# A change to a kernel

A Trainium2 kernel in Tile. Each change is traced through the code before it is run; then its result is given, and at the end why.

## The inputs

From the reference program:

~~~python
D_MODEL = 2048
BATCH = 1
SEQ = 256
DEPTH = 1
DEC_BATCH = 8
DEC_SEQ = 4
PAST_LEN = 2048
PAGE_SIZE = 128
D_CONV = D_MODEL // 2
CONV_A_WIDTH = 3
N_HEADS = 8
HEAD_DIM = 128
D_GDN = N_HEADS * HEAD_DIM
GDN_CONV_WIDTH = 4
CHUNK = 64
D_FF = 4 * D_MODEL
ALPHA = (2 * DEPTH) ** 0.25
BETA_INIT = (8 * DEPTH) ** -0.25
LN_EPS = 1e-5
NORM_EPS = 1e-6
SPLITS = (D_CONV, D_CONV, D_CONV, D_GDN, D_GDN, D_GDN, D_GDN, N_HEADS, N_HEADS, D_MODEL, D_MODEL)
D_PROJ = sum(SPLITS)
kernel_name = 'hybrid_shortconv_gdn_deepnorm_step'
_drawn_inputs = setup_inputs
def setup_inputs(seed: int = 0) -> dict:
    key = jax.random.key(seed)
    ks = jax.random.split(key, 24)
    f32 = jnp.float32
    nrm = lambda k, shape, s: jax.random.normal(k, shape, f32) * s
    col_scale = jnp.concatenate([
        jnp.ones((2 * D_CONV,), f32), jnp.full((D_CONV,), BETA_INIT, f32),
        jnp.ones((2 * D_GDN,), f32), jnp.full((D_GDN,), BETA_INIT, f32),
        jnp.ones((D_GDN + 2 * N_HEADS + 2 * D_MODEL,), f32)])
    dt = jnp.exp(jax.random.uniform(ks[5], (DEPTH, N_HEADS), f32, np.log(1e-3), np.log(1e-1)))
    return {
        'x_prompt': nrm(ks[0], (BATCH, SEQ, D_MODEL), 1.0),
        'x_sample': nrm(ks[1], (DEC_BATCH, DEC_SEQ, D_MODEL), 1.0),
        'state_conv_a': nrm(ks[2], (DEPTH, DEC_BATCH, CONV_A_WIDTH - 1, D_CONV), 1.0),
        'state_gdn_conv': nrm(ks[3], (DEPTH, DEC_BATCH, GDN_CONV_WIDTH - 1, 3 * D_GDN), 1.0),
        'state_gdn': nrm(ks[4], (DEPTH, DEC_BATCH, N_HEADS, HEAD_DIM, HEAD_DIM), 0.1),
        'w_in': nrm(ks[6], (DEPTH, D_MODEL, D_PROJ), D_MODEL ** -0.5) * col_scale,
        'conv_a_w': nrm(ks[7], (DEPTH, CONV_A_WIDTH, D_CONV), CONV_A_WIDTH ** -0.5),
        'gdn_conv_w': nrm(ks[8], (DEPTH, GDN_CONV_WIDTH, 3 * D_GDN), GDN_CONV_WIDTH ** -0.5),
        'a_log': jnp.log(jax.random.uniform(ks[9], (DEPTH, N_HEADS), f32, 1.0, 16.0)),
        'dt_bias': dt + jnp.log(-jnp.expm1(-dt)),
        'gdn_norm_w': 1.0 + nrm(ks[10], (DEPTH, HEAD_DIM), 0.02),
        'w_a_out': nrm(ks[11], (DEPTH, D_CONV, D_MODEL), BETA_INIT * D_CONV ** -0.5),
        'w_b_out': nrm(ks[12], (DEPTH, D_GDN, D_MODEL), BETA_INIT * D_GDN ** -0.5),
        'w_o': nrm(ks[13], (DEPTH, D_MODEL, D_MODEL), BETA_INIT * D_MODEL ** -0.5),
        'ln1_g': 1.0 + nrm(ks[14], (DEPTH, D_MODEL), 0.02),
        'ln1_b': nrm(ks[15], (DEPTH, D_MODEL), 0.02),
        'w_up': nrm(ks[16], (DEPTH, D_MODEL, D_FF), BETA_INIT * D_MODEL ** -0.5),
        'w_down': nrm(ks[17], (DEPTH, D_FF, D_MODEL), BETA_INIT * D_FF ** -0.5),
        'ln2_g': 1.0 + nrm(ks[18], (DEPTH, D_MODEL), 0.02),
        'ln2_b': nrm(ks[19], (DEPTH, D_MODEL), 0.02),
    }
def setup_inputs(seed=0):
    import zlib
    import numpy as np
    out = dict(_drawn_inputs(seed))
    spreads = {}
    factors = {'gdn_norm_w': 32.5, 'ln1_g': 7.372, 'ln1_b': 7.294, 'ln2_g': 8.091, 'ln2_b': 8.28}
    for name, (base, spread) in spreads.items():
        noise = np.random.default_rng([zlib.crc32(name.encode()), seed]).standard_normal(out[name].shape)
        drawn = base * np.exp(spread * noise) if base else spread * noise
        out[name] = __import__('jax').numpy.asarray(drawn.astype(out[name].dtype))
    for name, factor in factors.items():
        out[name] = (out[name] * factor).astype(out[name].dtype)
    return out
~~~

## The kernel

This version passes the check below. Parts that the changes do not touch are left out, as marked.

~~~python
from contextlib import ExitStack
import numpy as np
import concourse.bass as bass
import concourse.tile as tile
from concourse import mybir
from concourse._compat import with_exitstack
F32 = mybir.dt.float32
F32R = mybir.dt.float32r
I32 = mybir.dt.int32
AF = mybir.ActivationFunctionType
ALU = mybir.AluOpType
PSUM = bass.MemoryType.PSUM
P = 128
# ... lines 14 to 28 left out
KB = 4
AHEAD = 3
def _constants():
    k = np.arange(P)[:, None]
    m = np.arange(P)[None, :]
    f = {}
    f["ident"] = k == m
# ... lines 36 to 50 stand in the diff
    f["lcums"] = inb & (ks <= mt)
    f["lrems"] = inb & (ks > mt)
    f["lsp"] = ks == mt
    same = k // 4 == m // 4
    f["l4"] = same & (k <= m)
    f["mbias4"] = np.where(same & (k <= m), 0.0, -1e30)
    f["mask1s"] = same & (k % 2 == 0) & (m == k + 1)
    f["sel"] = (k // 32) == (np.arange(8)[None, :] % 4)
    f["bm3"] = (ks >= 0) & (ks // 4 == np.arange(8)[None, :])
    f["bmask"] = (k % 32) // 4 == np.arange(8)[None, :]
    f["hmask"] = (k // 64) == np.arange(2)[None, :]
    f["nlow"] = -np.concatenate([k // 64 == 1, (k // 32) % 2 == 1], 1).astype(np.float32)
    offs, cols, o = {}, [], 0
    f["sel96"] = (m >= 96) & (k % 32 == m - 96)
# ... lines 65 to 71 stand in the diff
            offs["early" if n == early[0] else "late"] = o
        a = np.broadcast_to(np.asarray(a, np.float32), (P, a.shape[1]))
        offs[n] = (o, o + a.shape[1])
        o += a.shape[1]
        cols.append(a)
# ... lines 77 to 84 stand in the diff
        io[n] = (o, o + a.shape[1])
        o += a.shape[1]
        cols.append(np.asarray(a, np.int32))
    im = np.ascontiguousarray(np.concatenate(cols, 1), dtype=np.int32)
    return fm, offs, im, io
CF, CF_AT, CI, CI_AT = _constants()
@with_exitstack
def hybrid_kernel(ctx: ExitStack, tc: tile.TileContext, A):
    nc = tc.nc
    ctx.enter_context(tc.manual_schedule())
    def pool(name, bufs=1, **kw):
        return ctx.enter_context(tc.tile_pool(name=name, bufs=bufs, **kw))
    cp = pool("cp")
    wp = pool("wp", 4)
    xp = pool("xp")
# ... lines 100 to 105 stand in the diff
        return f"{s}{counter[0]}"
    def gtile():
        n = nm("g")
        return gp.tile([P, 512], F32, tag="g", name=n)
    def bc(ap, n):
        sh = list(ap.shape)
        return ap.unsqueeze(len(sh)).to_broadcast(sh + [n])
    def bmid(ap, n):
        sh = list(ap.shape)
        return ap.unsqueeze(1).to_broadcast([sh[0], n] + sh[1:])
    act, dve, pe, gps, sp = nc.scalar, nc.vector, nc.tensor, nc.gpsimd, nc.sync
    def tt(out, a, b, op):
        dve.tensor_tensor(out=out, in0=a, in1=b, op=op)
    def stt(out, a, s, b, o0, o1):
        dve.scalar_tensor_tensor(out=out, in0=a, scalar=s, in1=b, op0=o0, op1=o1)
    MUL, ADD, SUB, MIN, MAX = ALU.mult, ALU.add, ALU.subtract, ALU.min, ALU.max
# ... lines 122 to 133 left out
    def load(i, steps=(), between=()):
# ... lines 135 to 137 left out
        t = wp.tile([P, KB, GW], F32, tag="raw", name=nm("raw"))
# ... lines 139 to 142 left out
        for step in steps or (kb,):
            sp.dma_start(dst[:, k:k + step], src[:, k:k + step])
# ... lines 145 to 148 left out
    def split_hi(i, step=KB):
        if i < len(blocks):
            his[i] = wp.tile([P, KB, GW], F32R, tag="hi", name=nm("hi"))
            for k in range(0, KB, step):
                act.copy(his[i][:, k:k + step], raw[i][:, k:k + step])
    def split_lo(i, step=KB):
        if i < len(blocks):
            los[i] = wp.tile([P, KB, GW], F32R, tag="lo", name=nm("lo"))
            r = raw[i] if blocks[i][0].get("by_token") else raw.pop(i)
            for k in range(0, KB, step):
                tt(los[i][:, k:k + step], r[:, k:k + step], his[i][:, k:k + step], SUB)
    def matmuls(i):
# ... lines 161 to 164 left out
        if first:
            for m in members:
                m["ps"] = acp.tile([P, 2, 512], F32, tag="acc", name=nm("acc"))
# ... lines 168 to 190 left out
    NE, NL = CF_AT["early"], CF_AT["late"]
    cf = cp.tile([P, NE], F32, name="cf")
    ci = cp.tile([P, CI.shape[1]], I32, name="ci")
# ... lines 194 to 196 left out
    def cst(n):
        a, b = CF_AT[n]
        if a >= NL:
            return ph["late"][:, a - NL:b - NL]
        return cf[:, a:b] if a < NE else cfe[:, a - NE:b - NE]
    def msk(n):
        a, b = CI_AT[n]
        return ci[:, a:b]
    ident = cst("ident")
    ones = cst("ones")
    xh = xp.tile([P, KT, NT], F32R, tag="XH", name="xh")
    xl = xp.tile([P, KT, NT], F32R, tag="XL", name="xl")
    hw = cp.tile([P, 24, 28], F32, name="hw")
    hwa = cp.tile([P, 8, 19], F32, name="hwa")
    lnp = cp.tile([P, 33], F32, name="lnp")
# ... lines 212 to 218 stand in the diff
    acts_x = lambda: (xh, xl)
    hooks = {}
    def conv_evac(sec, G, p):
        def piece(t):
            hh = 2 * p + t
            ti = sec * 8 + 4 * G + hh
# ... lines 225 to 263 left out
    for G in range(2):
# ... lines 265 to 272 left out
    def h_evac(p):
        def f(ps):
            hs = gd["pool"].tile([P, 2, NT], F32, tag="hs", name=nm("hs"))
# ... lines 276 to 278 left out
    def gc_evac(p):
        def f(ps):
# ... lines 281 to 283 left out
            if p == 0:
                gps.memset(pc[:, :, 0:2], 0.0)
# ... lines 286 to 316 left out
    def z_evac(p):
        def f(ps):
            sz = gd["pool"].tile([P, 2, NT], F32, tag="hs", name=nm("sz"))
# ... lines 320 to 328 left out
    def sig_evac(ps):
        sg = ph["pool"].tile([P, 2, NT], F32, tag="sg", name=nm("sg"), bufs=2)
# ... lines 331 to 336 left out
    def yb_evac(p):
        def f(ps):
# ... lines 339 to 342 left out
            t = ph["pool"].tile([P, 2, NT], F32, tag="yt", name=nm("yt"), bufs=2)
# ... lines 344 to 346 left out
            tt(ph["ml"][:, s, :], t, ph["mh"][:, s, :], SUB)
# ... lines 348 to 354 left out
    def wo_evac(p):
        q = slice(2 * p, 2 * p + 2)
        def resid(ps):
            pl = ph["pool"]
            if p == 0:
                ph["dl"] = pl.tile([P, KT, NX], F32R, tag="R3", name="dl")
                ph["dh"] = pl.tile([P, KT, NX], F32R, tag="R4", name="dh")
# ... lines 362 to 366 left out
                act.copy(hmr, ones)
                act.copy(dh[:, :, NT:NX], gbc)
                tt(dl[:, :, NT:NX], gbc, dh[:, :, NT:NX], SUB)
            ph["s"] = pl.tile([P, 2, NT], F32, tag="yt", name=nm("s"), bufs=2)
# ... lines 371 to 373 left out
            if p:
                tt(dd, dd, bmid(ph["c"], 2), SUB)
# ... lines 376 to 378 left out
        def shift(ps):
            cps = gtile()
# ... lines 381 to 383 left out
            tt(dd, dd, bmid(ph["c"], 2), SUB)
        def scaled(ps):
            dd, qa, da = ph["s"], ph["qa"], ph["da"]
            sd = ph["pool"].tile([P, 2, NT], F32, tag="sg", name=nm("sd"), bufs=2)
# ... lines 388 to 391 left out
            tt(ph["dl"][:, q, 0:NT], sd, ph["dh"][:, q, 0:NT], SUB)
        def sums(ps):
# ... lines 394 to 397 left out
            else:
                s2 = ph["pool"].tile([P, 2, NT], F32, tag="sg", name=nm("sq"), bufs=2)
# ... lines 400 to 412 left out
    def high_low(src, tag):
        t = ph["pool"].tile([P, 2, NT], F32R, tag=tag, name=nm("hl"), bufs=2)
        act.copy(t[:, 0], src)
        tt(t[:, 1], src, t[:, 0], SUB)
        return t
    def row_sums(out, hl):
        for u in range(2):
            pe.matmul(out, hmr, hl[:, u], start=(u == 0), stop=(u == 1))
# ... lines 421 to 425 left out
    def norms(ps):
        s1, s2 = gtile(), gtile()
        for t, u in ((s1, "dahl"), (s2, "qahl")):
            row_sums(t[:, 0:NT], ph[u])
        dm, va, av, nb = ph["ln"]
        act.mul(dm, s1[:, 0:NT], INV_D)
        tt(va, dm, dm, MUL)
        stt(va, s2[:, 0:NT], INV_D, va, MUL, SUB)
        act.activation(va, va, AF.Sqrt, bias=epsc[:, 0:1])
        dve.reciprocal(out=av, in_=va)
        stt(nb, dm, -1.0, av, MUL, MUL)
        ph["acc"] = ph["pool"].tile([P, KT, NT], F32, tag="R1", name="acc")
    def normal(p):
        tl = {}
        q = slice(2 * p, 2 * p + 2)
        def f():
            _, _, av, nb = ph["ln"]
            t = ph["pool"].tile([P, 2, NT], F32, tag="yt", name=nm("x1"), bufs=2)
            tt(t, ph["dh"][:, q, 0:NT], ph["dl"][:, q, 0:NT], ADD)
            tt(t, t, bmid(av, 2), MUL)
            for u in range(2):
                k = 2 * p + u
                stt(t[:, u, :], nb, lnp[:, k:k + 1], t[:, u, :], MUL, ADD)
# ... lines 449 to 455 left out
        def f3():
            t, h = tl["t"], ph["dh"][:, q, 0:NT]
            act.copy(h, t)
            tt(ph["dl"][:, q, 0:NT], t, h, SUB)
# ... lines 460 to 462 left out
    def up_evac(c, p):
        tl = {}
        def f(ps):
            pl = ph["pool"]
            _, _, av, nb = ph["ln"]
            if p == 0:
                ph["hh"] = xp.tile([P, KT, NT], F32R, tag="XH", name=nm("hh"))
                ph["hl"] = xp.tile([P, KT, NT], F32R, tag="XL", name=nm("hl"))
            s = slice(2 * p, 2 * p + 2)
            r = pl.tile([P, 2, NT], F32, tag="sg", name=nm("r"), bufs=2)
            q = pl.tile([P, 2, NT], F32, tag="yt", name=nm("r2"), bufs=2)
# ... lines 474 to 478 left out
            w = pl.tile([P, 2, 2], F32, tag="w2", name=nm("w2"), bufs=2)
            act.copy(w, ps[:, :, NT:NX])
            tt(q, ps[:, :, 0:NT], bmid(av, 2), MUL)
            for u in range(2):
                stt(q[:, u, :], nb, w[:, u, 0:1], q[:, u, :], MUL, ADD)
                act.activation(r[:, u, :], q[:, u, :], AF.Relu, bias=w[:, u, 1:2])
            tt(q, r, r, MUL)
        def f2(ps):
            s = slice(2 * p, 2 * p + 2)
            act.copy(ph["hh"][:, s, :], tl["q"])
            tt(ph["hl"][:, s, :], tl["q"], ph["hh"][:, s, :], SUB)
# ... lines 490 to 508 left out
    def tail_consts():
        g3 = ph["pool"].tile([P, KT, NT], F32, tag="R2", name="g3").rearrange("p k t -> p (k t)")
        ph["g2"], ph["b2"], ph["late"] = g3[:, 0:D], g3[:, D:2 * D], g3[:, 2 * D:2 * D + CF.shape[1] - NL]
        gps.dma_start(ph["g2"], A["ln2_g"].to_broadcast([P, D]))
        gps.dma_start(ph["b2"], A["ln2_b"].to_broadcast([P, D]))
        gps.dma_start(ph["late"], A["cf"][:, NL:])
    def tail_tiles():
        pl = ph["pool"]
        g4 = pl.tile([P, D + 512], F32R, tag="R4", name="g4")
        ph["m5"], ph["st5"] = g4[0:6, 0:D], [g4[0:6, D + P * b:D + P * b + P] for b in range(2)]
        r5 = pl.tile([P, KT * NX], F32, tag="R3", name="r5")
# ... lines 520 to 528 left out
        sp.dma_start(r5[0:3, 0:D], A["ln2_g"].to_broadcast([3, D]))
        sp.dma_start(r5[3:6, 0:D], A["ln2_b"].to_broadcast([3, D]))
        sp.dma_start(ph["g2f"], A["ln2_g"].rearrange("o (k p) -> p (o k)", p=P))
        for t, n in (("gs", "ln2_g"), ("bs", "ln2_b")):
            ph[t] = pl.tile([P, 2, NT], F32, tag="sg", name=t, bufs=2).rearrange("p a t -> p (a t)")[:, 0:512]
            for j in range(4):
                gps.dma_start(ph[t][32 * j:32 * j + 32], A[n][:, 512 * j:512 * j + 512].to_broadcast([32, 512]))
        gps.memset(ph["sm"][:, 11:12], 1.0)
        gps.memset(ph["fin"][:, 0, 0:1], 12.0 * P)
        gps.memset(ph["fin"][:, 1, 0:1], 14.0 * P)
    def tail_rows(n):
# ... lines 540 to 543 left out
        tt(lo, raw_, m5, SUB)
        dve.tensor_scalar(out=m5, in0=m5, scalar1=cst("rowhi")[0:6, 0:1], scalar2=None, op0=MUL)
        stt(m5, lo, cst("rowlo")[0:6, 0:1], m5, MUL, ADD)
# ... lines 547 to 559 left out
    def block_rows(u):
        bt = ph["bt"][:, u].rearrange("p (b q) s -> p q b s", b=2)
        for w in range(4):
            for q in range(4):
                (act.copy if q % 2 else gps.tensor_copy)(ph["bn"][32 * q:32 * q + 32, :, 4 * u + w, :],
                                                         bt[32 * w:32 * w + 32, q])
    def block_moves(u, qs):
        yv = ph["Y"][:, 0, 768 * u:768 * u + 768].rearrange("p (k w f) -> p w k f", k=6, w=4)
        for q in qs:
            for w in range(4):
                (act.copy if w % 2 else gps.tensor_copy)(yv[32 * q:32 * q + 32, w],
# ... lines 571 to 585 left out
    def sample_products():
        s4 = gtile()
# ... lines 588 to 593 left out
    def late_tiles(ps):
# ... lines 595 to 600 left out
        for j in range(4):
            (act.copy if j % 2 else gps.tensor_copy)(ph["bnq"][:, j], ph["bns"][32 * j:32 * j + 32].rearrange("p k s -> p (k s)"))
        g = gtile()
# ... lines 604 to 607 left out
    def sample_means(step):
        sm = ph["sm"]
        mq, mr = sm[0:32, 20:22], sm[:, 22:24]
        if step == 0:
# ... lines 612 to 614 left out
            for j in range(4):
                (act.copy if j % 2 else gps.tensor_copy)(mr[32 * j:32 * j + 32], mq)
# ... lines 617 to 621 left out
        stt(ph["Ys"], ph["sg2"], mr[:, 0:1], ph["gs"], SUB, MUL)
# ... lines 623 to 631 left out
    def first_tokens(i, k0):
        kept.append((his.pop(i), los.pop(i)))
        a = ph["acc"]
        if k0 == 0:
            ph["T0"] = acp.tile([P, 2, 512], F32, tag="acc", name=nm("acc"))[:, 0]
# ... lines 637 to 641 left out
            ph["sg2"] = gtile()
            sample_turn(2, True)
            pe.matmul(ph["sg2"][:, 256:512], cst("sel96"), ph["s4"], start=False, stop=True)
        products(ph["T0"][:, 256:512], 0, k0 // KB)
    def final():
# ... lines 647 to 649 left out
        T1 = acp.tile([P, 2, 512], F32, tag="acc", name=nm("acc"))[:, 0, 0:256]
# ... lines 651 to 654 left out
        def out(b, n):
            c = slice(512 * n, 512 * n + 512)
            sp.dma_start(A["y_prompt"][0, b * P:(b + 1) * P, c], Y[:, b, c])
        def centred(b, c, src):
            stt(Y[:, b, c], src, sm[:, 2 * b:2 * b + 1], g2[:, c], SUB, MUL)
# ... lines 660 to 669 left out
        def high(b, mv):
            act.copy(R[:, b].rearrange("p (q s) -> p q s", q=2)[:, :, 0:2], bc(mv, 2))
        def low(b, mv):
            R4 = R[:, b].rearrange("p (q s) -> p q s", q=2)
            tt(R4[:, :, 2], mv, R4[:, :, 0], SUB)
        def to_rows(b):
            pr = gtile()
            pe.transpose(pr[0:6, 0:P], R[:, b].bitcast(F32), ident)
            act.copy(ph["st5"][b], pr[0:6, 0:P])
# ... lines 679 to 681 left out
        for j in range(4):
            sp.dma_start(A["y_sample"].rearrange("b t f -> (b t) f")[:, 512 * j:512 * j + 512], Ys[32 * j:32 * j + 32])
# ... lines 684 to 690 left out
        high(0, sm[:, 10:12])
        finish_unit(0, 3)
        low(0, sm[:, 10:12])
# ... lines 694 to 699 left out
        w = gtile()
# ... lines 701 to 705 left out
        ws = [gtile() for _ in range(3)]
# ... lines 707 to 714 left out
        high(1, mv)
        centred(1, slice(1792, D), T1)
        low(1, mv)
# ... lines 718 to 743 left out
    gps.memset(ident, 0.0)
    gps.affine_select(out=ident, in_=ident, compare_op=ALU.not_equal, fill=1.0, base=0, pattern=[[-1, P]],
# ... lines 746 to 750 left out
    wps = gtile()
    def warm_up(n, u=4):
        for _ in range(n):
            pe.matmul(wps.rearrange("p (u c) -> p u c", u=4)[:, 0:u], warm, bmid(warm, u), start=True, stop=True)
# ... lines 755 to 763 left out
    raw[0] = wp.tile([P, KB, GW], F32, tag="raw", name=nm("raw"))
    def x_first(a, b):
        sp.dma_start(xr[0][:, :, a:b], xpr[:, :, a:b])
    def x_sample_in(c, queue=sp):
        queue.dma_start(xs4[:, c * P:c * P + P], xsr[c])
    def w_first(k, a=0, b=2):
        sp.dma_start(raw[0][:, 2 * k + a:2 * k + b, :],
# ... lines 771 to 778 left out
    sp.dma_start(xr[1], xpr[:, :, 512:1024])
# ... lines 780 to 782 left out
    sp.dma_start(xr[2], xpr[:, :, 1024:1536])
    x_sample_in(2)
    gps.memset(epsc[:, 0:1], LN_EPS)
    gps.memset(epsc[:, 1:2], NORM_EPS)
    gps.memset(epsc[:, 2:3], 1.28e-10)
    def later_loads():
        sp.dma_start(xr[3], xpr[:, :, 1536:2048])
        x_sample_in(3)
        load(5)
        sp.dma_start(hwr[0:96, :], A["state_gdn_conv"][0].rearrange("b j (g c) -> (b j g) c", g=4))
        sp.dma_start(hwr[96:112, :], A["gdn_conv_w"][0].rearrange("j (g c) -> (j g) c", g=4))
        sp.dma_start(har[0:64, :], A["state_conv_a"][0].rearrange("b j (g c) -> (b j g) c", g=4))
        sp.dma_start(har[64:76, :], A["conv_a_w"][0].rearrange("j (g c) -> (j g) c", g=4))
        sp.dma_start(lnr[0:16, :], A["ln1_g"].rearrange("o (k p) -> (o k) p", p=P))
        sp.dma_start(lnr[16:32, :], A["ln1_b"].rearrange("o (k p) -> (o k) p", p=P))
        sp.dma_start(lnr[32:33, :], A["gdn_norm_w"])
    def x_sample(i):
        g = gtile()
# ... lines 801 to 803 left out
        def out(copy=act.copy):
            copy(xv, gv)
            tt(xw, gv, xv, SUB)
        return out
    def x_steps(i, n=2):
        def prompt(u):
            gs = [gtile().rearrange("p (k t) -> p k t", k=2) for _ in range(0, 2, n)]
# ... lines 811 to 814 left out
            def out(k):
                def f(copy=act.copy):
# ... lines 817 to 819 left out
                    tt(xl[:, ks, 0:NP_], gv, xh[:, ks, 0:NP_], SUB)
# ... lines 821 to 839 left out
    def x_last():
        for k in (0, 2):
            ks, xv = slice(12 + k, 14 + k), xm.rearrange("p (k t) -> p k t", k=4)[:, k:k + 2]
            act.copy(xh[:, ks, 0:NP_], xv)
            tt(xl[:, ks, 0:NP_], xv, xh[:, ks, 0:NP_], SUB)
    def hist_tiles():
        g = gtile()
# ... lines 847 to 850 left out
    def hist_tiles2():
        hv = hw.rearrange("p (g u) c -> p u g c", u=6)
        g2 = gtile()
# ... lines 854 to 861 left out
    G_ = {}
    def gates(first):
# ... lines 864 to 870 left out
        for u in range(2):
            act.copy(wba[:, :, 16 * u:16 * u + 16], wbar)
        yield
        gb = gtile()
        for k in range(KT):
            w = k % 4
# ... lines 877 to 884 stand in the diff
        gt = gtile()
        for t, c in enumerate((0, 128, 160)):
            pe.transpose(gt[:, t * P:t * P + P], ba[:, c:c + P], ident)
        bs = cp.tile([P, 3, 16], F32, name="bs")
        dve.tensor_reduce(out=bs, in_=gt[:, 0:3 * P].rearrange("p (t w d c) -> p t d c w", t=3, w=4, d=2)[:, :, 0],
                          axis=mybir.AxisListType.X, op=ADD)
        yield
        be = cp.tile([P, 3, 2, 8], F32, name="be")
        beta, g = be[:, :, 0, :], be[:, :, 1, :]
        act.activation(beta, bs[:, :, 0:8], AF.Sigmoid)
        u = cp.tile([P, 3, 8], F32, name="gu")
        e = cp.tile([P, 3, 8], F32, name="ge")
        w = cp.tile([P, 3, 8], F32, name="gw")
        ea = cp.tile([P, 8], F32, name="gea")
        tt(u, bs[:, :, 8:16], bmid(arow[:, 1, :], 3), ADD)
# ... lines 900 to 903 left out
        stt(e, w, 1.0, e, SUB, SUB)
        act.activation(w, w, AF.Ln)
        tt(w, w, e, SUB)
        stt(w, u, 0.0, w, MAX, ADD)
        stt(g, w, -1.0, bmid(ea, 3), MUL, MUL)
        gg = cp.tile([P, 96], F32, name="gg")
        g2, gm = gg[:, 0:32].rearrange("p (a b c) -> p a b c", a=2, b=8), gg[:, 32:96].rearrange("p (a b) -> p a b", a=8)
        tt(g2, bc(g[:, 0:2, :], 2), cst("hmask").unsqueeze(1).unsqueeze(1).to_broadcast([P, 2, 8, 2]), MUL)
        tt(gm, bmid(g[:, 2, :], 8), bc(cst("bm3"), 8), MUL)
        sb = cp.tile([P, 2, 8], F32, name="gsb")
        for w4 in range(4):
            gps.tensor_copy(sb[32 * w4:32 * w4 + 32], be[96:128, 2])
        yield
        next(first)
        yield
        next(first)
        yield
        q = gtile()
        gp_ = g[:, 0:2, :]
        pe.matmul(q[:, 0:16], cst("lcum"), gp_, start=True, stop=True)
        pe.matmul(q[:, 16:32], cst("lrem"), gp_, start=True, stop=True)
# ... lines 925 to 930 stand in the diff
        act.activation(ge, q[:, 32:128], AF.Exp)
        act.mul(qt[:, 2], q[:, 0:16].rearrange("p (b h) -> p b h", b=2), -1.0)
        act.mul(qt[:, 3], qt[:, 0], -1.0)
        act.copy(qt[:, 4:6], be[:, 0:2].rearrange("p b q h -> p q b h"))
        gpt = cp.tile([P, 6, 4, 4], F32, name="gpt")
        gsw = cp.tile([P, 4, 4], F32, name="gsw")
# ... lines 937 to 939 left out
        for half in range(2):
            src = slice(64 * half, 64 * half + 64)
            for par in range(2):
                gps.tensor_copy(gv[64 * par:64 * par + 64, half], qv[src, par])
                gps.tensor_copy(gw[64 - 64 * par:128 - 64 * par, half], qv[src, par, 0])
        yield
        next(first)
        s4 = cp.tile([P, 4, 8], F32, name="s4")
        s1 = cp.tile([P, 4, 2], F32, name="s1")
        tt(s4[:, 0:2], q[:, 128:144].rearrange("p (q h) -> p q h", h=8), bmid(cst("sel"), 2), MUL)
        tt(s4[:, 2:4], sb, bmid(cst("sel"), 2), MUL)
        dve.tensor_reduce(out=s1.rearrange("p a b -> p (a b)"), in_=s4.rearrange("p q (g h) -> p (q g) h", h=4),
                          axis=mybir.AxisListType.X, op=ADD)
        sx = cp.tile([P, 4, 2], F32, name="sx")
# ... lines 954 to 958 left out
        G_.update(eg=gpt[:, 0], kd=gpt[:, 1], ngc=gpt[:, 2], neg=gpt[:, 3], beta=gpt[:, 4], g=gpt[:, 5], egs=gsw,
# ... lines 960 to 964 left out
    def gdn(G):
        pl = gd["pool"]
        hs = slice(4 * G, 4 * G + 4)
        pr = slice(2 * G, 2 * G + 2)
        kq, kqs, vf, vfs = gd["kq", G], gd["kqs", G], gd["v", G], gd["vs", G]
        S0 = pl.tile([P, 4, 8, P], F32, tag="S0", name=nm("S0"))
        def states_in(hh):
            gps.dma_start(S0[:, hh], A["state_gdn"][0, :, 4 * G + hh].rearrange("b d e -> d b e"))
        def T(shape, tag):
            return pl.tile(shape, F32, tag=tag, name=nm(tag))
        def qc(ap):
            return ap.rearrange("p c r -> p (c r)")
        b4 = T([P, 1152], "b4")
        Es, Ts, Xs, nMs, aTs, Us, vs, vns, junk2 = (b4[:, P * u:P * u + P] for u in range(9))
        kqm = b4.rearrange("p (a h x) -> p a h x", a=2, h=4)
        sqr = T([P, 1024], "vmh")
        junk = sqr[:, 192:320]
        U128 = T([P, 8, P], "U128")
        aT = T([P, 8, P], "aT")
# ... lines 984 to 990 stand in the diff
        rows = (slice(0, 64), slice(64, 128))
        tl = {}
        kt = S0[:, 2:4].rearrange("p h b e -> p (h b e)").rearrange("p (h n) -> p h n", h=4)
        part = T([P, 4, 8], "part")
        s2 = [sqr[:, 512 + 256 * u:768 + 256 * u] for u in range(2)]
        def turn(hh):
# ... lines 997 to 1000 left out
        def total(hh):
            dve.tensor_reduce(out=part[:, hh], in_=s2[hh % 2].rearrange("p (n e) -> p n e", e=32),
                              axis=mybir.AxisListType.X, op=ADD)
        ktv = kt.rearrange("p (r a) (c s b e) -> p a s b c r e", a=2, c=4, s=2, b=2)
        red4 = T([P, 4, 8], "red4")
# ... lines 1006 to 1010 left out
        def move_sums(s):
            for b in range(2):
                for i in range(4):
                    gps.tensor_copy(red4[64 * s + 32 * b:64 * s + 32 * b + 32, i].rearrange("p (c r) -> p c r", r=2),
                                    ptv[32 * i:32 * i + 32, 1 - s, b])
        for n in range(4):
            for f, hh in ((total, n - 2), (square, n - 1), (turn, n)):
                if hh >= 0:
                    f(hh)
            if n != 1 or G == 0:
# ... lines 1021 to 1045 stand in the diff
                par = hh % 2
                pe.matmul(kk2[c // 2][rows[par], c % 2 * 2 + hh // 2].rearrange("p a x -> p (a x)"), kq[:, hh, c, par, :],
                          kq[:, hh, c].rearrange("p a x -> p (a x)"), start=True, stop=True)
        halves = [(u, slice(4 * u, 4 * u + 4), par, rows[par]) for u in range(2) for par in range(2)]
        xt = T([P, 2, 8, 64], "xt")
# ... lines 1051 to 1057 stand in the diff
            act.activation(junk, sp2[:, u * P:u * P + P], AF.Square, accum_out=ss[:, 8 + 9 * u:9 + 9 * u])
        act.copy(kr, sp2[:, 0:P])
        move_k(gps.tensor_copy, 1, 0)
        yield
        act.activation(Ef, Ef, AF.Exp)
        for u, q4, par, r in halves:
            tt(Tm[r, q4], kk2[u][r, :, par], bmid(ident[r, 64 * par:64 * par + 64], 4), MUL)
        dve.tensor_reduce(out=ss[:, 0:8], in_=Tm, axis=mybir.AxisListType.X, op=ADD)
        yield
        nr = T([P, 9], "nr")
        rn = T([P, 9], "rn")
# ... lines 1069 to 1074 left out
        kdr = T([P, 4, 2], "kdr")
        brk = T([P, 4, 2], "brk")
        nbr = T([P, 4, 2], "nbr")
        tt(brk, G_["beta"][:, :, pr], rk, MUL)
        stt(nbr, brk, -1.0, rk, MUL, MUL)
        nM = T([P, 8, 64], "gl")
        tt(nM, Ef, bc(qc(nbr), 64), MUL)
        tt(Ef, Ef, bc(rn[:, 0:8], 64), MUL)
        for u, q4, par, r in halves:
            tt(nM[r, q4], kk2[u][r, :, par], nM[r, q4], MUL)
# ... lines 1085 to 1106 stand in the diff
        kraw, ktok = (sqr[:, 512 + 256 * u:768 + 256 * u] for u in range(2))
        sc = T([P, 4], "sc")
        srk, snk = rn[:, 8:9], nr[:, 8:9]
        tt(kdr, G_["kd"][:, :, pr], rk, MUL)
        tt(sc[:, 0:1], G_["s_kd"][:, G:G + 1], srk, MUL)
# ... lines 1112 to 1118 stand in the diff
        vtv = vt.rearrange("p (r c a e) -> p c r a e", r=2, c=4, a=4)
        def move_v(j):
            for w in range(4):
                (gps.tensor_copy if w % 2 else act.copy)(v[32 * w:32 * w + 32, :, :, 32 * j:32 * j + 32],
                                                         vtv[32 * j:32 * j + 32, :, :, w])
        ut = T([P, 512], "U")
        Uf, Tf, Xcf = ut[:, 0:256], ut[:, 256:512], Tm.rearrange("p q c -> p (q c)")[:, 0:256]
        U, Tc, Xc = (u.rearrange("p (q c) -> p q c", q=8) for u in (Uf, Tf, Xcf))
        kqx = b4.rearrange("p (a h b x) -> p a h b x", a=2, h=4, x=36)
        def spread_kq(a):
            for u in range(2):
                gps.tensor_copy(kqx[:, a, :, :, 16 * u:16 * u + 4], kqs[:, u, :, 4 * a:4 * a + 4, :])
        def states_of(a):
            if a == 0:
                tl["pk"] = gtile()
            o = tl["pk"][:, a * P:a * P + P]
            for b in range(4):
                for hh in range(4):
                    pe.matmul(o[32 * hh:32 * hh + 32], kqm[:, a, hh, 32 * b:32 * b + 32], S0[:, hh, 4 * a + b, :],
                              start=(b == 0), stop=(b == 3))
            act.copy(kraw[:, a * P:a * P + P], o)
        def pairs(out, a, b):
            for q in range(8):
                for w in range(4):
# ... lines 1143 to 1160 stand in the diff
        yield
        if G == 0:
            yield
        while cur[0] < mark["kqv_end", G] + 3:
            yield
        dve.transpose(out=vt, in_=vf.rearrange("p r c a x -> p (r c a x)"))
        kdf = kdec.rearrange("p c r x -> p (c r) x")
# ... lines 1168 to 1188 stand in the diff
            for r, d in zip(first, second):
                pe.matmul(px[d, q * 32:q * 32 + 32], nM[r, q, 32:64], Tc[r, q, :], start=True, stop=True)
        for r in second:
            act.copy(Xc[r], px[r, 0:256].rearrange("p (q c) -> p q c", q=8))
        states_of(1)
        move_v(3)
        yield
        gps.memset(U128, 0.0)
        for w in range(4):
            r = slice(32 * w, 32 * w + 32)
            gps.tensor_copy(U128[r, :, r], U[r])
        tt(vq, vq, bc(nr[:, 0:8], P), MUL)
# ... lines 1201 to 1203 left out
        for a in range(2):
            gps.tensor_copy(kraw.rearrange("p (u e a x) -> p a u e x", u=2, e=4, a=2)[:, a], kv[:, a])
        pq = gtile()
        for q in range(8):
            for r, d in zip(second, first):
                pe.matmul(pq[d, q * 32:q * 32 + 32], Xc[r, q, :], U[r, q, :], start=True, stop=True)
        for par, (d, r) in enumerate(zip(first, second)):
            act.copy(U128[d, :, r], pq[d, 0:256].rearrange("p (q c) -> p q c", q=8))
        yield
        dve.transpose(out=kso.rearrange("p u e -> p (u e)"), in_=kraw)
        osm = T([P, P], "osm")
        done = []
        kr3 = pl.tile([P, 4, P], F32R, tag="kr3", name=nm("kr3"))
        hl = pl.tile([P, 2, P], F32R, tag="kr2", name=nm("hl"))
        def quarters(out, src, side_):
            act.copy(hl[:, 0], src)
            tt(hl[:, 1], src, hl[:, 0], SUB)
            for hh in range(4):
                for w in range(4):
                    low = w // 2 if side_ == 0 else w % 2
                    d, r = out[32 * w:32 * w + 32, hh], hl[32 * hh:32 * hh + 32, low]
                    if side_ and w % 2:
                        act.copy(d, r)
                    else:
                        gps.tensor_copy(d, r)
                if hh % 2:
                    yield
        def sample():
            sp1 = gtile()
            pe.matmul(sp1[:, 0:128], kst, kst, start=True, stop=True)
            pe.matmul(sp1[:, 128:256], kst, qst, start=True, stop=True)
            pe.matmul(sp1[:, 256:384], G_["s_g"][:, G:G + 1].to_broadcast([P, P]), cst("l4"), start=True, stop=True)
            pe.transpose(sp1[:, 384:512], vfs.rearrange("p h b t -> p (h b t)"), ident)
            stt(Es, sp1[:, 256:384], G_["s_ngc"][:, G:G + 1], cst("mbias4"), ADD, ADD)
# ... lines 1238 to 1242 left out
            tt(Us, nMs, cst("mask1s"), MUL)
# ... lines 1244 to 1246 left out
            yield from quarters(kr3, kr, 0)
            pxs = gtile()
            pe.matmul(pxs[:, 0:P], nMs, Ts, start=True, stop=True)
            act.copy(Xs, pxs[:, 0:P])
            stt(vs, kso[:, 0, :], G_["s_neg"][:, G:G + 1], vs, MUL, ADD)
            act.mul(osm, kso[:, 1, :], G_["s_eg"][:, G:G + 1])
            yield
            pqs = gtile()
            pe.matmul(pqs[:, 0:P], Xs, Us, start=True, stop=True)
            dve.copy_predicated(Us, msk("s"), pqs[:, 0:P])
            yield
            pv_ = gtile()
            pe.matmul(pv_[:, 0:P], Us, vs, start=True, stop=True)
            act.mul(vns, pv_[:, 0:P], sc[:, 1:2])
            v3 = pl.tile([P, 4, P], F32R, tag="U", name=nm("v3"))
            yield from quarters(v3, vns, 1)
            yield
            po = gtile()
# ... lines 1265 to 1268 left out
            def spread(hh):
                if hh < 4:
                    vm[hh] = pl.tile([P, 8, P], F32R, tag=("vmh", "vml")[hh % 2], name=nm("vm"))
                    for b in range(8):
                        act.mul(vm[hh][:, b], v3[:, hh].bitcast(F32), cst("bmask")[:, b:b + 1])
            spread(0)
            yield
            for hh in range(4):
# ... lines 1277 to 1279 left out
                for j in range(2):
                    yield
                    pn = gtile()
                    pe.matmul(pn, kr3[:, hh], vm[hh][:, 4 * j:4 * j + 4, :], start=True, stop=True)
                    for u in range(4):
                        b = 4 * j + u
                        stt(S0[:, hh, b], S0[:, hh, b], G_["egls"][:, b, 4 * G + hh:4 * G + hh + 1],
# ... lines 1287 to 1289 left out
        def store(hh):
            gps.dma_start(A["new_gdn_sample"][0, :, 4 * G + hh].rearrange("b d e -> d b e"), S0[:, hh])
# ... lines 1292 to 1294 left out
        S = T([P, 4, P], "E")
        o = T([P, 4, 2, P], "xt")
        for c in range(4):
            blk, half = c // 2, c % 2
            if c:
                p1 = gtile().rearrange("p (h x) -> p h x", h=4)
# ... lines 1301 to 1303 left out
                for hh in range(4):
                    r = rows[hh % 2]
                    stt(v[r, c, hh // 2, :], p1[r, hh, :], G_["neg"][r, c, 2 * G + hh // 2:2 * G + hh // 2 + 1],
                        v[r, c, hh // 2, :], MUL, ADD)
                for par in range(2):
                    r = rows[1 - par]
                    tt(o[r, c], p1[r, par::2, :], bc(G_["egs"][r, c, pr], P), MUL)
                yield
            p2 = gtile()
            for p in range(2):
                pe.matmul(p2[:, p * P:(p + 1) * P], U128[:, 2 * c + p, :], v[:, c, p, :], start=True, stop=True)
            tt(v[:, c], p2[:, 0:256].rearrange("p (r x) -> p r x", r=2), bc(brk[:, c, :], P), MUL)
# ... lines 1316 to 1318 left out
            p3, p4 = [gtile()[:, 0:256].rearrange("p (h c) -> p h c", h=2) for _ in range(2)], gtile()
# ... lines 1320 to 1330 left out
            else:
                for hh in range(4):
                    stt(S[:, hh, :], S[:, hh, :], G_["egl"][:, blk, 4 * G + hh, half:half + 1],
# ... lines 1334 to 1338 left out
        gps.dma_start(A["new_gdn_prompt"][0, 0, hs].rearrange("h d e -> d h e"), S)
        while not done:
            yield
        so = T([P, 9], "so")
# ... lines 1343 to 1347 left out
        sq9 = T([P, 9], "sq9")
        act.mul(sq9, ss[:, 9:18], 1.28e-4)
        stt(so, so, 1.0 / P, sq9, MUL, ADD)
        act.activation(so, so, AF.Sqrt, bias=epsc[:, 2:3])
        dve.reciprocal(out=so, in_=so)
        tt(of, of, bc(so[:, 0:8], P), MUL)
# ... lines 1354 to 1358 left out
        for w in range(4):
            for j in range(4):
                h = 4 * G + 1 - w // 2
                ao = gd["ao"][32 * j:32 * j + 32, 1, h:4 * G + 4:2, 0:NP_].rearrange("p r (c t x) -> p t r c x", c=4, t=2)
                (gps.tensor_copy if j % 2 else act.copy)(ao[:, w % 2], otv[32 * w:32 * w + 32, j])
# ... lines 1364 to 1366 left out
        pt = gtile()
# ... lines 1368 to 1370 left out
    def states_out(t0, t1, npr, n, tag, prompt, sample):
        st = gd["pool"].tile([P, t1 - t0, 32], F32, tag=tag, name=nm("st"))
# ... lines 1373 to 1375 left out
        for i in range(4):
            for dst, r0, r1 in ((prompt, 0, npr), (sample.rearrange("b j c -> (b j) c"), npr, n)):
                gps.dma_start(dst.rearrange("r (t i c) -> i r t c", i=4, c=32)[i], st[32 * i + r0:32 * i + r1])
    def side():
        first = gdn(0)
        yield from gates(first)
        for G in range(2):
            while cur[0] < mark["kqv", G] + 20 or aux:
                yield
            yield from first if G == 0 else gdn(G)
# ... lines 1386 to 1391 left out
    his[0] = wp.tile([P, KB, GW], F32R, tag="hi", name=nm("hi"))
    los[0] = wp.tile([P, KB, GW], F32R, tag="lo", name=nm("lo"))
    t, h0, l0 = raw.pop(0), his[0], los[0]
    def split_first(k):
        for u in (2 * k, 2 * k + 1):
            act.copy(h0[:, u], t[:, u])
            tt(l0[:, u], t[:, u], h0[:, u], SUB)
# ... lines 1399 to 1417 left out
    tt(l0[:, 0], t[:, 0], h0[:, 0], SUB)
    act.copy(h0[:, 1], t[:, 1])
    tt(l0[:, 1], t[:, 1], h0[:, 1], SUB)
    fill.extend([second_tile, idle, idle, idle, second_half])
    rest = [lambda: sp.dma_start(cf[:, 128:], A["cf"][:, 128:NE]),
            lambda: sp.dma_start(cfe, A["cf"][:, NE:NL]),
            lambda: sp.dma_start(wbar, w_in[:, C_BA:C_BA + 16].rearrange("(k p) c -> p k c", p=P)),
            lambda: (sp.dma_start(ci, A["ci"]),
                     sp.dma_start(arow[:, 0, :], A["a_log"].to_broadcast([P, 8])),
                     sp.dma_start(arow[:, 1, :], A["dt_bias"].to_broadcast([P, 8])))]
# ... lines 1428 to 1434 left out
    for i in range(len(blocks)):
# ... lines 1436 to 1449 left out
        if i == 7:
# ... lines 1451 to 1455 left out
            for w in gd["w1"]:
                gps.memset(w[:, 0:3], 0.0)
            gps.memset(stBA, 0.0)
# ... lines 1459 to 1483 left out
        if i == mark["merge"]:
# ... lines 1485 to 1490 left out
            def halves(key, r, src):
                for q in range(2):
# ... lines 1493 to 1495 left out
                    tt(r[:, s8, 0:NT], src[:, s, :], r[:, s, 0:NT], SUB)
# ... lines 1497 to 1514 left out
        if i == 2:
            x_turn()
            x_moves(gps.tensor_copy, range(10))
# ... lines 1518 to 1535 left out
def kernel(**inputs):
    import concourse.bacc as _bacc
    from concourse.bass_utils import run_bass_kernel_spmd as _run
    nc = _bacc.Bacc("TRN2", target_bir_lowering=False, num_devices=1)
    arrays, aps = {}, {}
    given = {n: np.ascontiguousarray(inputs[n]) for n in _INS}
    given["cf"], given["ci"] = CF, CI
    for name, a in given.items():
        arrays[f"in_{name}_dram"] = a
        aps[name] = nc.dram_tensor(f"in_{name}_dram", a.shape, mybir.dt.from_np(a.dtype), kind="ExternalInput").ap()
    for i, (name, shape) in enumerate(_OUTS):
        aps[name] = nc.dram_tensor(f"out_{i}_dram", shape, F32, kind="ExternalOutput").ap()
# ... lines 1548 to 1551 left out
~~~

## The check

Each version is built for the chip and then run in the instruction-level simulator with its race detector on. The run must end, and the outputs must be finite and agree with the reference within bounds. A version can fail by a data race, a semaphore race, a deadlock, NaN or inf, wrong values, a read of memory that it has not written, or a refusal by the build. The simulator fills memory that was never written with NaN and refuses most reads of bytes that still belong to an earlier tile. Tile gives a tile its slot at its first write; tiles of one tag take their slots in the order in which the code first writes them, while other ready work may be reordered; a deadlock over slots is found when the kernel is built.

## Change 1, to the kernel above

~~~diff
--- before.py
+++ after.py
@@ -36,15 +36,12 @@
     f["lcum"] = (k <= m) & (k // 64 == m // 64)
     f["lrem"] = (k > m) & (k // 64 == m // 64)
     f["ones"] = np.ones((P, P))
-    f["hm"] = k // 64 == m // 64
     i = np.arange(64)[None, :]
-    f["lc"] = (k % 64) <= i
     f["mbias"] = np.where((k % 64) <= i, 0.0, -1e30)
-    f["mask8"] = (k % 64) // 8 == i // 8
-    f["m8"] = (k % 32) // 8 == i[:, 0:32] // 8
-    f["i8"] = k % 8 == np.arange(8)[None, :]
-    f["i8u"] = k % 8 < np.arange(8)[None, :]
-    f["bo8"] = k // 8 == m // 8
+    f["mask16"] = (k % 64) // 16 == i // 16
+    f["m16"] = (k % 32) // 16 == i[:, 0:32] // 16
+    f["i16"] = k % 16 == np.arange(16)[None, :]
+    f["i16u"] = k % 16 < np.arange(16)[None, :]
     ks = k - 96
     mt = m % 32
     inb = (ks >= 0) & (ks // 4 == mt // 4)
@@ -65,7 +62,7 @@
     sign = np.where(k < 3, -1.0, 1.0)
     f["rowhi"] = np.isin(k, (0, 2, 3, 5)) * sign
     f["rowlo"] = np.isin(k, (1, 4)) * sign
-    early = ("hm", "bo8", "lcum", "lrem", "lcums", "lrems", "lsp", "bm3", "hmask")
+    early = ("lcum", "lrem", "lcums", "lrems", "lsp", "bm3", "hmask")
     late = ("sel96", "rowhi", "rowlo")
     for n, a in [(n, a) for n, a in f.items() if n not in early + late] + [(n, f[n]) for n in early + late]:
         if n in (early[0], late[0]):
@@ -77,8 +74,7 @@
     fm = np.ascontiguousarray(np.concatenate(cols, 1), dtype=np.float32)
     g = {}
     j, i = k % 32, i[:, 0:32]
-    for s in (8, 16):
-        g[s] = (j // (2 * s) == i // (2 * s)) & ((j // s) % 2 == 0) & ((i // s) % 2 == 1)
+    g[16] = (j // 16 == 0) & (i // 16 == 1)
     g["s"] = same & ((k // 2) % 2 == 0) & ((m // 2) % 2 == 1)
     io, cols, o = {}, [], 0
     for n, a in g.items():
@@ -100,6 +96,7 @@
     ap_ = pool("ap")
     acp = pool("acp", 2, space=PSUM)
     gp = pool("gp", 4, space=PSUM)
+    dp = pool("dp", space=bass.MemoryType.DRAM)
     counter = [0]
     def nm(s):
         counter[0] += 1
@@ -212,7 +209,10 @@
     wbar = ao0[:, NL - NE:NL - NE + 16 * KT].rearrange("p (k c) -> p k c", c=16)
     arow = cp.tile([P, 2, 8], F32, name="arow")
     epsc = cp.tile([P, 3], F32, name="epsc")
-    hmr, bo8 = (cp.tile([P, P], F32R, name=n) for n in ("hmr", "bo8"))
+    hmr = cp.tile([P, P], F32R, name="hmr")
+    sums_d = dp.tile([4, 2, 256], F32, name="sums_d")
+    low_d = [dp.tile([8, 16, P], F32, name=f"low_d{G}") for G in range(2)]
+    high_d = [dp.tile([8, 16, 64], F32, name=f"high_d{G}") for G in range(2)]
     stBA = cp.tile([P, 32, 32], F32, name="stBA")
     stB, stA = stBA[:, 0:24, 0:27], stBA[:, 24:32, 0:18]
     gd = {}
@@ -877,8 +877,6 @@
             pe.matmul(gb[32 * w:32 * w + 32, 0:NT], wba[:, k, :], xf[0][:, k] if k < 12 else xf[1][:, k - 12],
                       start=k < 4, stop=k >= KT - 4)
         yield
-        for t, n in ((hmr, "hm"), (bo8, "bo8")):
-            act.copy(t, cst(n))
         ba = gd["pool"].tile([P, 2, NT], F32, tag="hs", name="ba")[:, 0, :]
         act.copy(ba, gb[:, 0:NT])
         yield
@@ -925,6 +923,13 @@
         pe.matmul(q[:, 32:128], ones, gg, start=True, stop=True)
         pe.matmul(q[:, 128:136], cst("lcums"), g[:, 2, :], start=True, stop=True)
         pe.matmul(q[:, 136:144], cst("lrems"), g[:, 2, :], start=True, stop=True)
+        by_row = gp_.rearrange("p b (g r a) -> p r g a b", g=2, r=2)
+        for r in range(2):
+            pe.matmul(q[0:8, 144 + P * r:144 + P * r + P], by_row[:, r], cst("lcum"), start=True, stop=True)
+        gq = cp.tile([8, 256], F32, name="gq")
+        act.copy(gq.rearrange("p (s r x) -> p s r x", s=2, r=2),
+                 q[0:8, 144:400].rearrange("p (r s x) -> p s r x", r=2, s=2))
+        sp.dma_start(sums_d.rearrange("n b x -> (n b) x"), gq)
         ge = cp.tile([P, 96], F32, name="gexp")
         qt = cp.tile([P, 6, 2, 8], F32, name="qt")
         act.activation(qt[:, 0:2], q[:, 0:32].rearrange("p (q b h) -> p q b h", q=2, b=2), AF.Exp)
@@ -984,7 +989,7 @@
         gps.memset(b4, 0.0)
         states_in(0)
         states_in(1)
-        gl = T([P, 4, 2, 64], "gl")
+        gl = T([P, 512], "gl")
         ss = T([P, 18], "ss")
         kdec = T([P, 4, 2, P], "kdec")
         kst, qst = (kqs[:, u].rearrange("p h b t -> p (h b t)") for u in range(2))
@@ -1021,25 +1026,17 @@
                 yield
         total(2)
         square(3)
-        tt(gl, bc(G_["g"][:, :, pr], 64),
-           cst("lc").unsqueeze(1).unsqueeze(1).to_broadcast([P, 4, 2, 64]), MUL)
+        sp.dma_start(gl, sums_d[2 * G:2 * G + 2].rearrange("n b x -> n (b x)").unsqueeze(1).to_broadcast([2, 64, 512]))
         gps.memset(aT, 0.0)
         yield
         total(3)
-        glf = gl.rearrange("p c r x -> p (c r x)")
-        glx = pl.tile([P, 2, 512], F32R, tag="vml", name=nm("glx"))
-        act.copy(glx[:, 0], glf)
         move_k(gps.tensor_copy, 0, 0)
         yield
-        tt(glx[:, 1], glf, glx[:, 0], SUB)
         move_k(act.copy, 0, 1)
         yield
         sp2 = gtile()
         pe.transpose(sp2[:, 0:128], kst, ident)
         pe.transpose(sp2[:, 128:256], qst, ident)
-        gr = gtile()
-        for u in range(2):
-            pe.matmul(gr, hmr, glx[:, u], start=(u == 0), stop=(u == 1))
         kk2 = [gtile().rearrange("p (q a x) -> p q a x", q=4, a=2) for _ in range(2)]
         for c in range(4):
             for hh in range(4):
@@ -1051,7 +1048,7 @@
         X, Tm = xt[:, 0], xt[:, 1]
         E = T([P, 4, 2, 64], "E")
         Ef = E.rearrange("p c r x -> p (c r) x")
-        tt(E, gr.rearrange("p (c r x) -> p c r x", c=4, r=2), bc(G_["ngc"][:, :, pr], 64), ADD)
+        tt(E, gl.rearrange("p (c r x) -> p c r x", c=4, r=2), bc(G_["ngc"][:, :, pr], 64), ADD)
         tt(Ef, Ef, bmid(cst("mbias"), 8), ADD)
         kr = T([P, P], "kr")
         for u in range(2):
@@ -1085,22 +1082,26 @@
         yield
         for u, q4, par, r in halves:
             tt(aT[r, q4, 64 - 64 * par:128 - 64 * par], kk2[u][r, :, 1 - par], Ef[r, q4], MUL)
-        n8 = sqr[:, 0:64].rearrange("p (q j) -> p q j", q=8)
-        u8 = sqr[:, 64:128].rearrange("p (q j) -> p q j", q=8)
-        t8 = sqr[:, 128:192].rearrange("p (q j) -> p q j", q=8)
-        i8 = cst("i8")
-        tt(Tm, nM, bmid(cst("mask8"), 8), MUL)
-        yield
-        dve.tensor_reduce(out=n8, in_=Tm.rearrange("p q (b j) -> p q j b", b=8), axis=mybir.AxisListType.X, op=ADD)
-        tt(n8, n8, bmid(cst("i8u"), 8), MUL)
-        tt(n8, n8, bmid(i8, 8), ADD)
-        tt(X.rearrange("p q (k j) -> p q k j", k=8), n8.unsqueeze(2).to_broadcast([P, 8, 8, 8]),
-           i8.unsqueeze(1).unsqueeze(3).to_broadcast([P, 8, 8, 8]), MUL)
+        n16, u16, t16 = (sqr[:, P * u:P * u + P].rearrange("p (q j) -> p q j", q=8) for u in range(3))
+        n8 = sqr[:, 384:448].rearrange("p (q j) -> p q j", q=8)
+        i16 = cst("i16")
+        tt(Tm, nM, bmid(cst("mask16"), 8), MUL)
+        yield
+        dve.tensor_reduce(out=n16, in_=Tm.rearrange("p q (b j) -> p q j b", b=4), axis=mybir.AxisListType.X, op=ADD)
+        tt(n16, n16, bmid(cst("i16u"), 8), MUL)
+        tt(n16, n16, bmid(i16, 8), ADD)
+        act.copy(n8, n16[:, :, 8:16])
+        sp.dma_start(low_d[G].rearrange("b k x -> (b k) x"), sqr[:, 0:P])
+        sp.dma_start(high_d[G].rearrange("b k x -> (b k) x"), sqr[:, 384:448])
         move_sums(1)
         yield
-        Xf = X.rearrange("p q c -> p (q c)")
-        mx = pl.tile([P, 2, 512], F32R, tag="vml", name=nm("mx"))
-        act.copy(mx[:, 0], Xf)
+        low = pl.tile([P, 1024], F32, tag="vml", name=nm("low"))
+        high = X.rearrange("p q c -> p (q c)")
+        for t, d, k in ((low, low_d[G], 0), (high, high_d[G], 8)):
+            t_src = d[:, k:k + 8].rearrange("b k x -> b (k x)")
+            sp.dma_start(t, t_src.unsqueeze(1).to_broadcast([8, 16, t_src.shape[1]]))
+        low = low.rearrange("p (k q j) -> p q k j", k=8, q=8)
+        high = high.rearrange("p (k q j) -> p q k j", k=8, q=8)
         states_in(2)
         states_in(3)
         kso = T([P, 2, P], "kso")
@@ -1112,7 +1113,6 @@
         tt(sc[:, 1:2], G_["s_beta"][:, G:G + 1], srk, MUL)
         stt(sc[:, 2:3], sc[:, 1:2], -1.0, srk, MUL, MUL)
         yield
-        tt(mx[:, 1], Xf, mx[:, 0], SUB)
         yield
         v = T([P, 4, 2, P], "v")
         vt = U128.rearrange("p q x -> p (q x)")
@@ -1143,18 +1143,23 @@
                     r = slice(32 * w, 32 * w + 32)
                     pe.matmul(out[r, q * 32:q * 32 + 32], a(r, q, w), b[r, q, :], start=True, stop=True)
         yield
-        n88 = gtile()
-        for u in range(2):
-            pe.matmul(n88, bo8, mx[:, u], start=(u == 0), stop=(u == 1))
-        nb = n88.rearrange("p (q k j) -> p q k j", q=8, k=8)
-        dve.tensor_copy(u8, bmid(i8, 8))
-        for j in range(1, 8):
-            if j == 5 or j == 3 and G == 0:
-                yield
-            tt(t8[:, :, 0:j + 1], u8[:, :, 0:j + 1], nb[:, :, 0:j + 1, j], MUL)
-            dve.tensor_reduce(out=u8[:, :, j], in_=t8[:, :, 0:j + 1], axis=mybir.AxisListType.X, op=ADD)
-        tt(U.rearrange("p q (b j) -> p q b j", b=4), u8.unsqueeze(2).to_broadcast([P, 8, 4, 8]),
-           cst("m8").rearrange("p (b j) -> p b j", b=4).unsqueeze(1).to_broadcast([P, 8, 4, 8]), MUL)
+        def substitute(u, n):
+            for j in range(1, 8):
+                tt(t16[:, :, 0:j + 1], u[:, :, 0:j + 1], n[:, :, 0:j + 1, j], MUL)
+                dve.tensor_reduce(out=u[:, :, j], in_=t16[:, :, 0:j + 1], axis=mybir.AxisListType.X, op=ADD)
+                if j in (3, 5):
+                    yield
+        dve.tensor_copy(u16, bmid(i16, 8))
+        yield from substitute(u16, low)
+        lows = Tm.rearrange("p q (j k) -> p q j k", j=8)
+        tt(lows, u16[:, :, 0:8].unsqueeze(2).to_broadcast([P, 8, 8, 8]),
+           low[:, :, :, 8:16].rearrange("p q k j -> p q j k"), MUL)
+        dve.tensor_reduce(out=t16[:, :, 0:8], in_=lows, axis=mybir.AxisListType.X, op=ADD)
+        tt(u16[:, :, 8:16], u16[:, :, 8:16], t16[:, :, 0:8], ADD)
+        yield
+        yield from substitute(u16[:, :, 8:16], high)
+        tt(U.rearrange("p q (b j) -> p q b j", b=2), u16.unsqueeze(2).to_broadcast([P, 8, 2, 16]),
+           cst("m16").rearrange("p (b j) -> p b j", b=2).unsqueeze(1).to_broadcast([P, 8, 2, 16]), MUL)
         dve.transpose(out=Tf, in_=Uf)
         spread_kq(0)
         spread_kq(1)
@@ -1168,21 +1173,20 @@
         tt(kdf, kdf, bc(qc(kdr), P), MUL)
         dve.tensor_reduce(out=ss[:, 9:17], in_=red4.rearrange("p i n -> p n i"), axis=mybir.AxisListType.X, op=ADD)
         vq = v.rearrange("p c r x -> p (c r) x")
-        for s in (8, 16):
-            px = gtile()
-            pairs(px, lambda r, q, w: nM[r, q, 32 * (w % 2):32 * (w % 2) + 32], Tc)
-            act.copy(Xc, px[:, 0:256].rearrange("p (q c) -> p q c", q=8))
-            if s == 16:
-                move_v(1)
-            yield
-            pq = gtile()
-            pairs(pq, lambda r, q, w: Xc[r, q, :], U)
-            dve.copy_predicated(U, bmid(msk(s), 8), pq[:, 0:256].rearrange("p (q c) -> p q c", q=8))
-            dve.transpose(out=Tf, in_=Uf)
-            if s == 16:
-                states_of(0)
-            move_v(0 if s == 8 else 2)
-            yield
+        move_v(0)
+        yield
+        px = gtile()
+        pairs(px, lambda r, q, w: nM[r, q, 32 * (w % 2):32 * (w % 2) + 32], Tc)
+        act.copy(Xc, px[:, 0:256].rearrange("p (q c) -> p q c", q=8))
+        move_v(1)
+        yield
+        pq = gtile()
+        pairs(pq, lambda r, q, w: Xc[r, q, :], U)
+        dve.copy_predicated(U, bmid(msk(16), 8), pq[:, 0:256].rearrange("p (q c) -> p q c", q=8))
+        dve.transpose(out=Tf, in_=Uf)
+        states_of(0)
+        move_v(2)
+        yield
         px = gtile()
         first, second = ([slice(64 * par + 32 * u, 64 * par + 32 * u + 32) for par in range(2)] for u in range(2))
         for q in range(8):
~~~

### Trace

1. The diff, hunk by hunk.
 - Constants: `hm`, `lc`, `bo8`, `mask8`, `m8`, `i8`, `i8u` go; `mask16` [P,64], `m16` [P,32], `i16` and `i16u` [P,16] come. `early` now begins with `lcum`. Integer mask 8 goes, 16 stays.
 - Pools: `dp` in DRAM; `sums_d` [4,2,256], `low_d` [8,16,128] and `high_d` [8,16,64] for each G. `hmr` stays and `bo8` goes.
 - Gates: the copies into `hmr` and `bo8` go. Two matmuls write `q[0:8, 144:400]`; `gq` [8,256] is copied and stored to `sums_d`.
 - gdn: `gl` becomes [P,512], loaded from `sums_d`; tile `glx`, the `gr` matmuls and their product go. `E` is formed from `gl`.
 - 8-wide blocks become 16-wide: `n16`, `u16`, `t16`, `n8` in `sqr`; DRAM round trips give `low` (tag `vml`) and `high` (in X).
 - Substitution runs in two halves of 8; of the merges s=8 and s=16 only s=16 is left.

2. Are removed names still read? `hmr` was read in gdn by the `gr` matmuls, which are removed. Later `row_sums` reads it, after `act.copy(hmr, ones)` in `resid` at p == 0. The printed reads of `bo8` and `mx` are removed. `msk(16)` finds the integer key 16, which `g[16]` supplies: (j//16 == 0) & (i//16 == 1) for 32-wide indices equals the old formula at s=16. This closes.

3. Does the new output in `q` fit and is the group legal? Columns are 144 + 128r to 272 + 128r, so 144..271 and 272..399, below 512, in the one 2 KiB bank. Each matmul has `start=True, stop=True`. The Trainium skill's PSUM page says a first matmul clears bits and not data, so the completed sums at columns 0..143 keep their values. The reader is ScalarE, which may read PSUM. `gq` is in SBUF, so the DMA operand is legal.

4. What are the rows of these sums? `by_row` splits head h = 4g + 2r + a and gives order `p r g a b`. For fixed r the stationary has 2·2·2 = 8 columns, row 4g + 2a + b. `lcum` sums tokens within each 64-token half, so column m = 64s + x is half s, position x. Thus `q[row, 144 + 128r + 64s + x]` has order (r, s, x).

5. What order does `gq` get? The destination view is `"p (s r x) -> p s r x"`, and the source view is `"p (r s x) -> p r s x"`. Both are [8,2,2,64], and neither permutes a dimension. Element (0,1,x) goes from source offset 64 + x to destination offset 64 + x; element (1,0,x) from 128 + x to 128 + x. The copy is straight, and `gq` holds (r, s, x): offset 64 is r=0, s=1 and offset 128 is r=1, s=0.

6. What order does the reader need? `sums_d[2 * G:2 * G + 2]` takes n = 2G + a, and `n (b x)` gives 512 values per a, broadcast to 64 partitions each. So partitions 0..63 hold a=0 and 64..127 hold a=1, which agrees with `rows[hh % 2]`. `E` reads `"p (c r x) -> p c r x"` with c=4, r=2. The recurrence has `blk, half = c // 2, c % 2`, and `kk2` puts c and hh//2 in the same order. Within one b the needed order is (s, r, x): offset 64 must be s=0, r=1. It holds s=1, r=0. Offset 128 must be s=1, r=0 and holds s=0, r=1. Offsets 0 and 192 agree.

7. Does another operand repair it? The other term is `bc(G_["ngc"][:, :, pr], 64)`, whose fill is `gv[64 * par:..., half]` from `qv[src, par]`: indexed by c and the r of its own head, as before the change. Nothing swaps `sums_d`. So for c = 0 and 2 with r=1, and c = 1 and 3 with r=0, the exponent is gc_j of another head and another chunk minus gc_k of the own head. The fault is certain on every schedule.

8. How large does it get? Correctly, k <= j on one head gives gc_j - gc_k <= 0, so E <= 1. Swapped, with decay rates α (own) and β (other), it is about αk - βj, positive when α is larger. From the inputs, exp(a_log) is 1 to 16 and softplus of `dt_bias` is 0.001 to 0.1; the projection has unit spread, so the mean rate is about 1.65·A·dt. A typical head has 8·0.01·1.65 = 0.13 and a strong one 0.5 to 2. The swap pairs r=0 with r=1 in both directions, one direction per half, so in each of four pairs the faster head meets the slower one's sums in some chunks.

9. Does it stay finite? With a rate difference of 0.5, an entry near k=60 is exp(30). The entry of `nM` also has beta and a normalised dot product, perhaps 0.05, ln about -3. `substitute` multiplies along chains k1 < k2 < ...: each late link adds about 27, so four links pass 88, the fp32 limit. With a difference of only 0.15, links near 55 add 5 each; 15 links in a 16-block give about 75, and later merges lengthen the chains. One of four pairs with a difference above that is very likely. An infinity then meets zeros in the mask multiply by `m16` or opposite signs in the matmuls, and gives NaN.

10. Remaining places. `low`: DRAM row (b,k) holds (q j) = 128 values; k 0..7 gives 1024 per block, sent to 16 partitions; view `(k q j)` fits. `high`: rows k 8..15, 8·64 = 512 values; `n8` is `n16[:, :, 8:16]`. Both match. The source [8,16,1024] against a [P,1024] tile has equal counts; the Trainium skill does not say how the builder treats the differing ranks.

11. Substitution: `n16` has unit diagonal, so index j of the sum keeps u[j]. The cross term adds u[0:8]·low[:, 8:16] once, before the `high` half. At j=1 two entries are multiplied; at j=7, eight. `t16`, columns 256..383 of `sqr`, holds 8 per q, and `s2` starts at 512. The arithmetic of the 16-blocks is right.

12. Ordering of the round trips: `sums_d`, `low_d` and `high_d` are pool tiles, whose accesses Tile tracks and joins by semaphores. The riskiest of these, the `low` read after its store, is thereby ordered. `vml` keeps 4096 bytes (1024·4, as 2·512·4), so no space grows there.

13. Weighing: the unpermuted copy into `gq` is the one certain fault. The builder has no shape objection to it, since both views are [8,2,2,64]. Its effect is wrong decay factors; with the given decay spread the positive exponents overflow in the triangular inverse, so non-finite numbers are the likelier first sign, with finite wrong values as the alternative should the drawn rates be mild.

Verdict before the run: it produces NaN or inf (chance of passing: 3 in 100).

### Result

The version was refused by the build.

~~~text
AssertionError: matmul: the stationary operand (lhsT) lowers to [[48, 128], [4, 2], [1, 2], [16, 2]], which must be a [K, M] pattern with exactly one free dimension (got 4 dims including the partition dim); slice or rearrange lhsT so its free dims merge (the compiler back end: "RHS AP can only have one free dimension")
  line 1553, in kernel: hybrid_kernel(tc, aps)
  line 1474, in hybrid_kernel: next(sgen, None)
  line 1385, in side: yield from gates(first)
  line 928, in gates: pe.matmul(q[0:8, 144 + P * r:144 + P * r + P], by_row[:, r], cst("lcum"), start=True, stop=True)
~~~

## Why change 1 failed

Another version passed the same check. Against the failing version:

~~~diff
--- before.py
+++ after.py
@@ -908,6 +908,10 @@
         g2, gm = gg[:, 0:32].rearrange("p (a b c) -> p a b c", a=2, b=8), gg[:, 32:96].rearrange("p (a b) -> p a b", a=8)
         tt(g2, bc(g[:, 0:2, :], 2), cst("hmask").unsqueeze(1).unsqueeze(1).to_broadcast([P, 2, 8, 2]), MUL)
         tt(gm, bmid(g[:, 2, :], 8), bc(cst("bm3"), 8), MUL)
+        by_row = cp.tile([P, 16], F32, name="by_row")
+        for r in range(2):
+            gps.tensor_copy(by_row[:, 8 * r:8 * r + 8].rearrange("p (n a b) -> p n a b", n=2, a=2),
+                            g[:, 0:2, :].rearrange("p b (n r a) -> p r n a b", n=2, r=2)[:, r])
         sb = cp.tile([P, 2, 8], F32, name="gsb")
         for w4 in range(4):
             gps.tensor_copy(sb[32 * w4:32 * w4 + 32], be[96:128, 2])
@@ -923,9 +927,9 @@
         pe.matmul(q[:, 32:128], ones, gg, start=True, stop=True)
         pe.matmul(q[:, 128:136], cst("lcums"), g[:, 2, :], start=True, stop=True)
         pe.matmul(q[:, 136:144], cst("lrems"), g[:, 2, :], start=True, stop=True)
-        by_row = gp_.rearrange("p b (g r a) -> p r g a b", g=2, r=2)
         for r in range(2):
-            pe.matmul(q[0:8, 144 + P * r:144 + P * r + P], by_row[:, r], cst("lcum"), start=True, stop=True)
+            pe.matmul(q[0:8, 144 + P * r:144 + P * r + P], by_row[:, 8 * r:8 * r + 8], cst("lcum"),
+                      start=True, stop=True)
         gq = cp.tile([8, 256], F32, name="gq")
         act.copy(gq.rearrange("p (s r x) -> p s r x", s=2, r=2),
                  q[0:8, 144:400].rearrange("p (r s x) -> p s r x", r=2, s=2))
@@ -1147,7 +1151,7 @@
             for j in range(1, 8):
                 tt(t16[:, :, 0:j + 1], u[:, :, 0:j + 1], n[:, :, 0:j + 1, j], MUL)
                 dve.tensor_reduce(out=u[:, :, j], in_=t16[:, :, 0:j + 1], axis=mybir.AxisListType.X, op=ADD)
-                if j in (3, 5):
+                if j == 5 or j == 3 and G == 0:
                     yield
         dve.tensor_copy(u16, bmid(i16, 8))
         yield from substitute(u16, low)
@@ -1174,7 +1178,8 @@
         dve.tensor_reduce(out=ss[:, 9:17], in_=red4.rearrange("p i n -> p n i"), axis=mybir.AxisListType.X, op=ADD)
         vq = v.rearrange("p c r x -> p (c r) x")
         move_v(0)
-        yield
+        if G == 0:
+            yield
         px = gtile()
         pairs(px, lambda r, q, w: nM[r, q, 32 * (w % 2):32 * (w % 2) + 32], Tc)
         act.copy(Xc, px[:, 0:256].rearrange("p (q c) -> p q c", q=8))
~~~

The refused line is `pe.matmul(q[0:8, 144 + P * r:144 + P * r + P], by_row[:, r], cst("lcum"), ...)`. Its second operand is the stationary one. `be` is `[P, 3, 2, 8]`, so a partition row has 48 elements, and `g` is `be[:, :, 1, :]`, with step 16 between the b entries.

The view `"p b (g r a) -> p r g a b"` with r fixed leaves g with step 4, a with step 1 and b with step 16, two entries each. That is the message's `[[48, 128], [4, 2], [1, 2], [16, 2]]`. Merging g with a would need a g step of 2, and merging a with b would need an a step of 32, so three free dimensions remain.

The deciding rule, one free dimension for lhsT, comes from the message. The Trainium skill's SBUF page says that an operand is a start address with step and count pairs.

The repair allocates `by_row` as a `[P, 16]` tile and fills it with `gps.tensor_copy` at offset 8r + 4n + 2a + b. `by_row[:, 8 * r:8 * r + 8]` is then one contiguous free dimension in the same row order. This cures the fault: the same eight columns reach the matmul.

On a chip. The build refuses this version, so no program exists and nothing reaches a chip.

The trace in hindsight. Step 4 went wrong. It named the stationary's "2·2·2 = 8 columns" and used `by_row` as if it were packed, without working out its steps. Step 3 checked the output, bank and reader but not this input. `be`'s shape, the slice for `g` and the rearrange give steps 4, 1 and 16 before any run.

Step 5 misquotes the source view. The code has `"p (r s x) -> p s r x"`, which does permute: destination offset 64 (s=0, r=1) takes source offset 128 (r=1, s=0). `gq` therefore holds (s, r, x), the order that step 6 requires. The swap in step 6, the "Nothing swaps" of step 7 and the overflow in steps 8 and 9 all fall with it. Step 13 then calls this correct copy the one certain fault. The passing version keeps that copy unchanged, so it has no second fault there. Step 4's row order 4g + 2a + b was right. Step 11 has a small slip that decides nothing: `t16` has 128 columns for 8 values of q, so it holds 16 per q, of which the code uses at most 8.

To carry over. When a change makes a rearranged or sliced view the stationary operand of a matmul, write out its step and count pairs and check that the free dimensions merge into one. Copy each rearrange string exactly before deriving an index order from it.
